# A change to a kernel

A Trainium2 kernel in raw Bass. Each change is traced through the code before it is run; then its result is given, and at the end why.

## The inputs

From the reference program:

~~~python
D_MODEL = 1024
BATCH = 1
SEQ = 512
DEPTH = 1
ROPE_THETA = 500000.0
EPS = 1e-6
Q_BLOCK = 128
NEG = -1e30
MLA_HEADS = 8
MLA_NOPE = 64
MLA_ROPE = 32
MLA_QK = MLA_NOPE + MLA_ROPE
MLA_V = 64
MLA_Q_LORA = 768
MLA_KV_LORA = 256
NSA_HEADS = 8
NSA_KV_GROUPS = 2
NSA_REP = NSA_HEADS // NSA_KV_GROUPS
NSA_HEAD = 64
NSA_ROT = NSA_HEAD // 4
CMP_LEN = 32
CMP_STRIDE = 16
CMP_HIDDEN = 256
SEL_LEN = 64
SEL_TOP = 8
SEL_Q_BLOCK = 64
WINDOW = 256
N_NSA_BRANCH = 3
FORCE_BONUS = 1e4
KV_W = NSA_KV_GROUPS * NSA_HEAD
N_BRANCH = 2
D_FF = -(-8 * D_MODEL // (3 * 256)) * 256
N_MOD = 6
IN_SIZES = (MLA_Q_LORA, MLA_KV_LORA, MLA_ROPE, NSA_HEADS * NSA_HEAD,
            KV_W, KV_W, KV_W, KV_W, KV_W, KV_W,
            NSA_HEADS * N_NSA_BRANCH, D_MODEL, D_MODEL)
D_IN = sum(IN_SIZES)
DEPTH_2 = 2
HEAD_DIM = 64
N_HEADS = D_MODEL // HEAD_DIM
N_HEADS_A = N_HEADS // 4
N_HEADS_B = N_HEADS // 4
N_HEADS_C = N_HEADS - N_HEADS_A - N_HEADS_B
WIDTH_A = N_HEADS_A * HEAD_DIM
def setup_inputs(seed=0):
    out = dict(first_inputs(seed))
    for name, value in second_inputs(seed + 1).items():
        if name != "x":
            out[name + "_2"] = value
    return out
def setup_inputs(seed=0):
    import zlib
    import numpy as np
    out = dict(_drawn_inputs(seed))
    spreads = {}
    factors = {'norm1_gain': 8.0,
     'mla_q_a_gain': 8.0,
     'mla_kv_a_gain': 8.0,
     'mla_q_gain': 8.0,
     'mla_k_gain': 8.0,
     'nsa_q_gain': 8.0,
     'nsa_kc_gain': 8.0,
     'nsa_ks_gain': 8.0,
     'nsa_kw_gain': 8.0,
     'cmp_pos_k': 8.0,
     'cmp_w1_k': 3.048,
     'cmp_w2_k': 3.172,
     'cmp_pos_v': 4.097,
     'norm2_gain': 7.092,
     'g_mix_2': 2.992,
     'lambda_k1_2': 4.108,
     'lambda_q2_2': 2.84,
     'g_diff_2': 42.848,
     'g_ffn_2': 7.945,
     'conv_b_2': 15.498,
     'g_final_2': 22.924}
    for name, (base, spread) in spreads.items():
        noise = np.random.default_rng([zlib.crc32(name.encode()), seed]).standard_normal(out[name].shape)
        drawn = base * np.exp(spread * noise) if base else spread * noise
        out[name] = __import__('jax').numpy.asarray(drawn.astype(out[name].dtype))
    for name, factor in factors.items():
        out[name] = (out[name] * factor).astype(out[name].dtype)
    return out
~~~

## The kernel

This version passes the check below. Parts that the changes do not touch are left out, as marked.

~~~python
import math
from contextlib import ExitStack
import numpy as np
import concourse.bass as bass
from concourse import mybir
D_MODEL, SEQ = 1024, 512
P = 128
KD = D_MODEL // P
TT = SEQ // P
LAYERS = 2
MLA_HEADS, MLA_NOPE, MLA_ROPE, MLA_V = 8, 64, 32, 64
MLA_QK = MLA_NOPE + MLA_ROPE
Q_LORA, KV_LORA = 768, 256
HEADS, GROUPS, HD = 8, 2, 64
# ... lines 15 to 61 left out
def build(nc, xT_d, slabs_d, ada_d, c_d, cols_d, rows_d, consts_d, strips_d, pos_d, cpos_d,
# ... lines 63 to 67 left out
    with ctx:
        def sb(name, shape, dt=f32):
            return ctx.enter_context(nc.sbuf_tensor(name, shape, dt))
        def sem(name):
            return ctx.enter_context(nc.semaphore(name))
# ... lines 73 to 78 left out
        rows = sb("rows", [P, NROW])
        consts = sb("consts", [P, NCONST])
        strip2 = sb("strip2", [P, SEQ])
        mod = sb("mod", [P, N_ADA])
        trig = sb("trig", [P, 2, TT, N_FREQ])
        ctrig = sb("ctrig", [P, 2, ROT // 2])
        posi = sb("posi", [P, 2 * TT + 1], i32)
        stats = sb("stats", [P, 256])
# ... lines 87 to 93 stand in the diff
        def at(name, offset, shape, dt=f32):
            n = 4 * int(np.prod(shape[1:]))
            assert offset + n <= arena_size, (name, offset + n)
            return nc.alloc_sbuf_tensor_at(name, shape, dt, offset=arena_at + offset)
# ... lines 98 to 166 left out
        z2 = at("z2", 32768, [P, 6, TT, 512])
        t4 = at("t4", 81920, [P, KD + 1, SEQ])
        T2 = at("T2", 0, [P, 16, SEQ])
        T2a = at("T2a", 57344, [P, 8, SEQ])
# ... lines 171 to 176 stand in the diff
        diag = at("diag", 116736, [P, P])
        tok = stats[:, 248:252]
        ratio = stats[:, 252:256]
# ... lines 180 to 182 left out
        PS = ctx.enter_context(nc.psum_tensor("PS", [P, 8, 512], f32))
# ... lines 184 to 192 left out
        ident, mean_w = const("ident"), const("mean")
        causal = const("causal")
        halves, quarters = small[:, 32:34], small[:, 34:38]
# ... lines 196 to 212 left out
        banks_drained, bank_done, bank_free = sem("banks_drained"), sem("bank_done"), sem("bank_free")
# ... lines 214 to 236 left out
        q_taken_act, q_taken_dve = sem("q_taken_act"), sem("q_taken_dve")
        kv_done, kv_taken = sem("kv_done"), sem("kv_taken")
        mla_sq, mla_sum, mla_root, mla_inv = sem("mla_sq"), sem("mla_sum"), sem("mla_root"), sem("mla_inv")
# ... lines 240 to 245 stand in the diff
        probsT_ready, copied_act, copied_dve = sem("probsT_ready"), sem("copied_act"), sem("copied_dve")
        pv_done, out_used = sem("pv_done"), sem("out_used")
        stored = sem("stored")
        block = ctx.enter_context(nc.Block())
        @block.sync
        def _(sp):
# ... lines 252 to 254 left out
            def load_slab(slot, n):
                src = slabs_d[n] if isinstance(n, int) else slabs_d[ds(n, 1)].rearrange("o p f -> (o p) f")
                sp.dma_start(raw[:, slot, :], src).then_inc(slab_loaded[slot], 16)
            def load_ada(slot, n, home):
                sp.dma_start(home[:, slot, :], ada_d[n]).then_inc(ada_loaded[slot], 16)
# ... lines 260 to 267 left out
            for dst, src in ((cols[:], cols_d), (consts[:], consts_d)):
                sp.dma_start(dst, src).then_inc(const_loaded, 16)
# ... lines 270 to 272 left out
            for dst, src in ((rows[:], rows_d.partition_broadcast(P)), (strip2[:], strips_d[0]),
# ... lines 274 to 278 left out
                sp.dma_start(dst, src).then_inc(rest_loaded, 16)
# ... lines 280 to 283 left out
            def some_ada(m0, home, first=None):
                for k in range(KD):
                    if m0 + k >= 2:
                        sp.wait_ge(ada_used, m0 + k - 1)
# ... lines 288 to 312 left out
        def _(pool):
# ... lines 314 to 393 left out
        class Place:
            def __init__(self):
                self.meets = self.slab = self.drain = self.norms = self.bank = 0
# ... lines 397 to 399 left out
        def meeting(name, eng, at_):
            def meet(n=1):
                for _ in range(n):
                    at_.meets += 1
                    eng.drain().then_inc(arrived[name], 1)
                    for other in ("pe", "act", "dve"):
                        eng.wait_ge(arrived[other], at_.meets)
            return meet
        def slab_view(t, slot, k, n):
# ... lines 409 to 415 stand in the diff
                self.scores, self.values, self.sums = [], [], []
                for m, jb in enumerate(jobs):
                    self.sums.append([sum(len(x["q"]) for x in jobs[:m]) + c for c in range(len(jb["q"]))])
                    for j in (3, 0, 2, 1):
# ... lines 420 to 447 stand in the diff
            return j == TT - 1 and len(jb["q"]) == 1
        def key_range(job, j):
            lo = max(0, j - 2) if job["window"] else 0
            return lo, j - lo + 1
        def job(q, k, v, out, strip=None, window=False, coef=None, mode="set", turned_by=None):
            return dict(q=q if isinstance(q, tuple) else (q,), k=k, v=v, out=out, strip=strip, window=window, coef=coef, mode=mode, turned_by=turned_by)
# ... lines 454 to 466 left out
        mla_jobs = [job(mla_q[h], mla_k[h], lambda kb, h=h: kv_x[:, kb, h, MLA_QK:],
                        O_mla[:, :, 64 * h:64 * h + 64], causal, turned_by=h + 1) for h in range(MLA_HEADS)]
        mla_turns = []
        for h in range(MLA_HEADS):
            mla_turns.append((lambda tt, h=h: q_m[:, tt, MLA_QK * h:MLA_QK * h + MLA_QK], mla_q[h]))
            mla_turns.append((lambda tt, h=h: kv_x[:, tt, h, 0:MLA_QK], mla_k[h]))
        MLA_STEP0, MLA_STEPS = 30, 3
        ADA_STEPS = [10 + 3 * k for k in range(KD)] + [35 + 4 * k for k in range(KD)]
# ... lines 475 to 493 stand in the diff
        def apart(n, src, slots, slot0, masks):
            parts = [(slots[:, slot0 + i, :], masks[:, i:i + 1]) for i in range(masks.shape[1])]
            return (src, P, parts, []) if n % 2 == 0 else (src, P, [], parts)
        def turned_counts(items):
            out, a, d = [], 0, 0
            for _, _, acts, dves in items:
                a, d = a + len(acts), d + len(dves)
                out.append((a, d))
            return out
# ... lines 503 to 506 left out
        def nsa_parts(n):
            if n < REP:
                return [(qT_u[:, n, :], -HD ** -0.5)] + [(qT_n[:, 2 * n + g, :], halves[:, g:g + 1])
                                                        for g in range(GROUPS)]
# ... lines 511 to 523 stand in the diff
        c_splits = turn_split(lambda tt, i: z[:, 2, tt, 128 * i:128 * i + 128] if i < 4
                              else z[:, 3, tt, 128 * (i - 4):128 * (i - 4) + 128], c_hi, c_lo, 8,
                              [col("q_a", i) for i in range(6)] + [col("kv_a", i) for i in range(2)])
        om_splits = turn_split(lambda tt, i: O_mla[:, tt, 128 * i:128 * i + 128], OmT_hi, OmT_lo, 4)
        on_splits = turn_split(lambda tt, i: O_nsa[:, tt, 128 * i:128 * i + 128], OnT_hi, OnT_lo, 4)
        o2_splits = turn_split(lambda tt, i: O2[:, tt, 128 * i:128 * i + 128], o_hi, o_lo, 8)
        @block.tensor
        def _(pe):
            at_ = Place()
            meet = meeting("pe", pe, at_)
# ... lines 534 to 558 left out
            def part_waits(n=KD):
                base = at_.part
                at_.part += n
                return lambda k: pe.wait_ge(part_low, base + k + 1)
            def slab_tokens(slot, hi, lo, k0, nk, n, banks, halves, start, stop, ready=None,
                            banks_ready=None, between=None):
# ... lines 565 to 597 left out
            def input_tokens(hi, lo, n_chunks, t):
                low0 = KD * (at_.mixes)
                def ready(k):
# ... lines 601 to 609 left out
                def two(i, first):
# ... lines 611 to 656 left out
            def project_ffn(t, mean):
# ... lines 658 to 662 left out
                def one(slot, n, k0, start, stop):
# ... lines 664 to 672 left out
                base, par = at_.slab, at_.slab % 2
# ... lines 674 to 688 left out
            def gates():
                ready, par = part_waits(), at_.slab % 2
                for q in range(4):
                    if q >= 2:
                        pe.wait_ge(turned_dve, at_.turn_d - (2 if q == 2 else 0))
                    feature_slab_fill((par + q) % 2, q, at_.slab + q, g_hi, g_lo, ready if q == 0 else None)
                for q in range(4):
                    pe.wait_ge(banks_drained, at_.drain + q + 1)
# ... lines 697 to 699 left out
            def ffn_up():
                base, par, drained = at_.slab, at_.slab % 2, at_.ffn
                ready = part_waits()
                def pair(i, half, guarded):
# ... lines 704 to 716 left out
            def turn(items, split=False, bank0=0, ready=None):
                counts = None if split else turned_counts(items)
                for n, it in enumerate(items):
                    src, w = it[0], (P if split else it[1])
                    if ready:
                        ready(n)
                    if n >= 8 and split:
                        pe.wait_ge(turned_dve if n % 2 else turned_act,
                                   (at_.turn_d if n % 2 else at_.turn_a) + (n - 8) // 2 + 1)
                    elif n >= 8:
                        _, _, acts, dves = items[n - 8]
                        if acts:
                            pe.wait_ge(turned_act, at_.turn_a + counts[n - 8][0])
                        if dves:
                            pe.wait_ge(turned_dve, at_.turn_d + counts[n - 8][1])
                    for tt in range(TT):
                        last = nc.tensor.transpose(PS[0:w, (bank0 + n) % 8, 128 * tt:128 * tt + 128], src(tt), ident)
                    last.then_inc(turned, 1)
                at_.turn += len(items)
                at_.turn_a += len(items) if split else counts[-1][0]
                at_.turn_d += len(items) if split else counts[-1][1]
# ... lines 738 to 744 stand in the diff
                for m, j, _ in plan.values:
                    if on_vector(jobs[m], j):
                        d += 1
                        copies.append((copied_dve, d))
                    else:
                        a += 1
                        copies.append((copied_act, a))
                    at_.pair += len(jobs[m]["q"]) == 2
                    joined.append(at_.pair)
                n = len(plan.scores)
                for step in range(plan.steps):
                    if step < n:
                        m, c, j, _ = plan.scores[step]
                        lo, nb = key_range(jobs[m], j)
                        if banks_ready:
                            banks_ready(step)
                        if jobs[m]["turned_by"] and step % TT == 0:
                            pe.wait_ge(mla_act, jobs[m]["turned_by"])
                            pe.wait_ge(mla_dve, jobs[m]["turned_by"])
                        if step >= s_banks:
                            pe.wait_ge(scores_masked, g0 + step - s_banks + 1)
# ... lines 766 to 773 stand in the diff
                        if len(jobs[m]["q"]) == 2:
                            pe.wait_ge(combined, joined[v])
                        else:
                            pe.wait_ge(probs_ready, g0 + i + 1)
                        if v >= PT_BANKS:
                            pe.wait_ge(*copies[v - PT_BANKS])
                        for b in range(nb):
# ... lines 781 to 784 left out
                    for v in plan.pvs.get(step, ()):
                        m, j, _ = plan.values[v]
                        lo, nb = key_range(jobs[m], j)
                        pe.wait_ge(*copies[v])
                        if v % TT == 0 and m >= O_BANKS:
                            pe.wait_ge(out_used, m0 + m - O_BANKS + 1)
# ... lines 791 to 811 left out
            def compress_hidden(kv):
                pe.wait_ge(flat_ready, kv + 1)
                pe.wait_ge(cmpw_loaded[kv], 16)
                pe.wait_ge(banks_drained, 2)
# ... lines 816 to 929 left out
            base = at_.turn_d - KD
            for s in range(N_QB):
                pe.wait_ge(slab_split, at_.slab + 1)
                slab_tokens(at_.slab % 2, c_hi, c_lo, 2 * s, 2, Q_LORA, 4, 2, s == 0, s == N_QB - 1,
                            ready=lambda k: pe.wait_ge(turned_dve, base + k + 1),
                            banks_ready=(lambda tt: pe.wait_ge(turned_dve, base + 2 * tt + 2)) if s == 0 else None)
# ... lines 936 to 976 left out
            def on_bank_ready(n):
                pe.wait_ge(banks_drained, at_.drain - (3 if n < 2 else 2))
            turn(on_splits, split=True, ready=on_bank_ready)
            on_turned = at_.turn_d
            def om_bank_ready(b):
                if b < 4:
                    pe.wait_ge(turned_dve, on_turned - 3 + b)
                else:
                    pe.wait_ge(banks_drained, at_.drain - (1 if b < 6 else 0))
# ... lines 986 to 994 left out
                ffn_up()
                project_ffn(t, mean)
            mlp(t4)
# ... lines 998 to 1024 stand in the diff
                order = [i for _, i, _ in O2_TURNS] + [3]
                def o2_banks(b):
                    if b < 3:
                        pe.wait_ge(scores_masked, at_.tile)
                    elif b == 3:
                        pe.wait_ge(turned_dve, base + KD)
# ... lines 1031 to 1033 left out
                    else:
                        pe.wait_ge(out_used, m0 + len(two_jobs))
# ... lines 1036 to 1039 left out
                slab_features(at_.slab % 2, 2, 1024, lambda k: o_hi[:, k, :], lambda k: o_lo[:, k, :],
                              lambda b: b, True, False, ready=lambda k: pe.wait_ge(turned_dve, base + order.index(k) + 1),
                              bank_ready=o2_banks, order=(0, 1, 2, 4, 5, 6, 7, 3), after=last_turn)
                at_.slab += 1
                project(o_hi, o_lo, N_WOUT, lambda k: pe.wait_ge(turned_dve, base + order.index(k) + 1),
# ... lines 1045 to 1049 left out
        def _(act):
            at_ = Place()
            meet = meeting("act", act, at_)
# ... lines 1053 to 1068 left out
            def high_parts(t, hi, shift=None):
                for k in range(KD):
                    act.wait_ge(part_ready, at_.part + k + 1)
                    if shift is None:
                        A(hi[:, k, :], t[:, k, :], ACT.Copy).then_inc(part_hi, 1)
# ... lines 1074 to 1076 left out
            def gained(t, hi, gain):
                A(small[:, 8:9], eps_c, ACT.Sqrt)
                for k in range(KD):
                    act.wait_ge(x_ready, at_.x + k + 1)
                    A(PS[:, k, :] if k in (0, 2, 4) else t[:, k, :], xT[:, k, :], ACT.Square).then_inc(sq_ready, 1)
                    A(hi[:, k, :], xT[:, k, :], ACT.Copy, scale=gain[:, k:k + 1]).then_inc(gain_hi, 1)
# ... lines 1083 to 1087 left out
            def evacuate(dst, n_chunks):
                act.wait_ge(tok_inv, at_.mixes)
                with act.Fori(0, n_chunks // 2) as i:
                    for par in (0, 1):
# ... lines 1092 to 1094 left out
                        last.then_inc(banks_drained, 1)
                at_.slab += 2 * n_chunks
            def turn(items):
                for n, (_, w, acts, _) in enumerate(items):
                    if acts:
                        act.wait_ge(turned, at_.turn + n + 1)
                    for dst, scale in acts:
                        A(dst, PS[0:w, n % 8, :], ACT.Copy, scale=scale).then_inc(turned_act, 1)
                at_.turn += len(items)
            def turn_split_high(items, bank0=0):
                for n, (_, hi, lo, gain) in enumerate(items):
                    act.wait_ge(turned, at_.turn + n + 1)
                    A(hi, PS[:, (bank0 + n) % 8, :], ACT.Copy, scale=1.0 if gain is None else gain).then_inc(turned_act, 1)
# ... lines 1108 to 1110 left out
            def attend(jobs, ring, also=None):
                plan = Plan(jobs)
                g0, v0 = at_.tile, at_.value
                n = len(plan.scores)
                for step in range(plan.steps):
                    if step < n:
                        m, c, j, _ = plan.scores[step]
                        _, nb = key_range(jobs[m], j)
# ... lines 1119 to 1128 stand in the diff
                        m, j, _ = plan.values[v]
                        if on_vector(jobs[m], j):
                            continue
                        _, nb = key_range(jobs[m], j)
                        act.wait_ge(probsT_ready, v0 + v + 1)
                        if v >= PT_SLOTS:
                            act.wait_ge(pv_done, v0 + v - PT_SLOTS + 1)
                        A(turned_slot(ring, v, 128 * nb), PS[:, S_BANKS + v % PT_BANKS, 0:128 * nb],
                          ACT.Copy).then_inc(copied_act, 1)
                at_.tile += n
                at_.value += len(plan.values)
                at_.map += len(jobs)
# ... lines 1141 to 1149 left out
            def take(c, bank0, n):
                act.wait_ge(slab_used, n)
                A(z[:, c, :, :], PS[:, bank0:bank0 + 4, :], ACT.Copy).then_inc(banks_drained, 1)
# ... lines 1153 to 1159 left out
            A(c_stage[:, :, :, 1, :], staged, ACT.Copy).then_inc(stage_ready, 1)
# ... lines 1161 to 1163 left out
            for n in (0, 2):
                act.wait_ge(cmp_turned, n + 1)
                A(c_kT[:, n, :], PS[:, n, :], ACT.Copy).then_inc(cmp_act, 1)
# ... lines 1167 to 1172 left out
            A(stats[:, 0:40], stats[:, 0:40], ACT.Sqrt, scale=1.0 / HD, bias=eps_c).then_inc(heads_root, 1)
# ... lines 1174 to 1282 left out
            for q in range(N_GATE):
                act.wait_ge(slab_used, at_.slab + q + 1)
                A(gate[:, 2 * q:2 * q + 2, :], PS[:, 2 * (q % 4):2 * (q % 4) + 2, :],
                  ACT.Sigmoid).then_inc(banks_drained, 1)
            turn_split_high(on_splits)
            for k in range(KD):
                act.wait_ge(part_ready, at_.part + k + 1)
                A(m_hi[:, k, :], PS[:, k, :] if k < 2 else mrg[:, k, :], ACT.Copy).then_inc(part_hi, 1)
            at_.part += KD
            at_.slab += N_GATE + N_OM + N_ON + N_WOUT
            def mlp(layer):
# ... lines 1294 to 1300 left out
                def one(i, half, b):
# ... lines 1302 to 1318 left out
                    A(a_hi[:, fi, :], g.unsqueeze(1), ACT.Copy).then_inc(act_hi_ready, 1)
# ... lines 1320 to 1327 left out
                if layer is not None:
                    at_.conv += FB
            mlp(None)
            act.dma_start(strip2[:], strips_d[1]).then_inc(strip_loaded, 16)
            for layer in range(LAYERS):
# ... lines 1333 to 1356 stand in the diff
                mlp(layer)
            norm(t3, None)
            meet()
        @block.vector
        def _(dve):
            at_ = Place()
            meet = meeting("dve", dve, at_)
# ... lines 1364 to 1391 left out
            def banks(use):
                for b in range(8):
                    if b < 7:
                        dve.wait_ge(bank_done, at_.bank + b + 1)
# ... lines 1396 to 1399 left out
            def residual(n, t, factor=None, gained=None):
# ... lines 1401 to 1407 left out
                def use(k):
# ... lines 1409 to 1414 left out
                    if k in (3, 5, 7):
                        pair = k - 3
# ... lines 1417 to 1435 left out
            def turn(items):
                for n, (_, w, _, dves) in enumerate(items):
                    if dves:
                        dve.wait_ge(turned, at_.turn + n + 1)
                    for dst, scale in dves:
                        V.tensor_scalar(dst, PS[0:w, n % 8, :], scale, None, ALU.mult).then_inc(turned_dve, 1)
                at_.turn += len(items)
            def turn_split_low(items, bank0=0):
                for n, (_, hi, lo, gain) in enumerate(items):
                    dve.wait_ge(turned_act, at_.turn_a + n + 1)
                    V.scalar_tensor_tensor(out=lo, in0=PS[:, (bank0 + n) % 8, :], scalar=1.0 if gain is None else gain,
                                           in1=hi.bitcast(f32), op0=ALU.mult, op1=ALU.subtract
                                           ).then_inc(turned_dve, 1)
                at_.turn += len(items)
                at_.turn_a += len(items)
            def turn_counted(items):
                turn(items)
                at_.turn_a += turned_counts(items)[-1][0]
# ... lines 1454 to 1481 left out
            def attend(jobs, ring, s_banks=S_BANKS, also=None):
                plan = Plan(jobs)
                g0, v0 = at_.tile, at_.value
                n = len(plan.scores)
                for step in range(plan.steps):
                    if step < n:
# ... lines 1488 to 1505 stand in the diff
                        m, j, _ = plan.values[v]
                        if not on_vector(jobs[m], j):
                            continue
                        _, nb = key_range(jobs[m], j)
                        dve.wait_ge(probsT_ready, v0 + v + 1)
                        if v >= PT_SLOTS:
                            dve.wait_ge(pv_done, v0 + v - PT_SLOTS + 1)
                        V.tensor_copy(turned_slot(ring, v, 128 * nb),
                                      PS[:, S_BANKS + v % PT_BANKS, 0:128 * nb]).then_inc(copied_dve, 1)
                    for v in plan.takes.get(step, ()):
# ... lines 1516 to 1532 stand in the diff
                if jb["coef"] is not None:
                    then(V.tensor_tensor(inv, inv, jb["coef"], ALU.mult))
                o = PS[:, 6 + m % O_BANKS, 0:TT * HD].rearrange("p (t d) -> p t d", t=TT)
                by = inv.unsqueeze(2).to_broadcast([P, TT, HD])
                if jb["mode"] == "set":
                    V.tensor_tensor(jb["out"], o, by, ALU.mult)
                    dve.drain().then_inc(out_used, 1)
                else:
                    for tt in range(TT):
                        V.scalar_tensor_tensor(out=jb["out"][:, tt, :], in0=o[:, tt, :], scalar=inv[:, tt:tt + 1],
                                               in1=jb["out"][:, tt, :], op0=ALU.mult, op1=ALU.add)
                    dve.drain().then_inc(out_used, 1)
# ... lines 1545 to 1658 left out
            mn, sums = stats[:, 64:96], stats[:, 96:128]
# ... lines 1660 to 1769 left out
            def mlp(layer):
# ... lines 1771 to 1775 left out
                def one(i, half, b):
# ... lines 1777 to 1820 left out
            for layer in range(LAYERS):
                at_.slab += N_IN2
                drained = N_IN // 2 + 1 + N_GATE + 6 * layer
                for chunk, parts in enumerate((((0, 8, DIFF), (256, 8, DIFF)), ((256, 4, HD),), ((0, 4, HD),),
                                               ((0, 8, HD),), ((0, 8, HD),))):
                    dve.wait_ge(banks_drained, drained + chunk + 1)
# ... lines 1827 to 1833 left out
                    if chunk == 3:
                        for i, (a, b) in enumerate((("lq1", "lk1"), ("lq2", "lk2"))):
                            then(V.tensor_tensor_reduce(out=lam_junk[:], in0=row(a, layer * DIFF, DIFF),
# ... lines 1837 to 1844 stand in the diff
                    dve.wait_ge(strip_loaded, 16)
                def o2_low(n, i):
                    dve.wait_ge(turned_act, at_.turn_a + n + 1)
                    V.tensor_tensor(o2_splits[i][2], PS[:, 3, :], o2_splits[i][1].bitcast(f32), ALU.subtract
                                    ).then_inc(turned_dve, 1)
                def o2_also(step):
                    if step == DIFF_SUM:
                        dve.wait_ge(diff_sq, layer + 1)
                        V.tensor_reduce(out=stats[:, 0:16], in_=sq_2[:].rearrange("p (a d) -> p a d", d=HD), op=ALU.add,
                                        axis=AX.X).then_inc(diff_sum, 1)
                    if step == DIFF_SCALE:
                        dve.wait_ge(diff_root, layer + 1)
                        then(V.reciprocal(stats[:, 0:16], stats[:, 0:16]))
                        then(V.tensor_scalar(stats[:, 0:16], stats[:, 0:16], 1.0 - LAM_INIT[layer], None, ALU.mult))
# ... lines 1859 to 1868 stand in the diff
                residual(N_WOUT, t3)
                mlp(layer)
            norm(t3, None, None, col("final", 0, KD))
            meet()
# ... lines 1873 to 1911 left out
    for layer in range(LAYERS):
# ... lines 1913 to 1957 left out
~~~

## The check

Each version is built for the chip and then run in the instruction-level simulator with its race detector on. The run must end, and the outputs must be finite and agree with the reference within bounds. A version can fail by a data race, a semaphore race, a deadlock, NaN or inf, wrong values, a read of memory that it has not written, or a refusal by the build. The simulator fills memory that was never written with NaN and refuses most reads of bytes that still belong to an earlier tile. The race detector takes semaphore waits and drains, with what follows from them, as order. Queue order serves between TensorE's matmuls and transposes, except in the row-tile case below; on another engine it does not order a compute instruction's write after an earlier compute instruction's read, whatever the distance. It also counts as data races, when nothing orders them, two engines on one PSUM bank and 32-partition quadrant, reads included; two matmuls from different row tiles of one tiling mode into one bank and quadrant; and two Pool instructions in which different Q7 cores both read or both write the same 16 partitions, the cores being counted from each operand's start partition. A wait on an engine's compute instruction covers its earlier compute instructions. Most reads of SBUF or PSUM bytes last written under another tensor's name are refused, padding included.

## Change 1, to the kernel above

~~~diff
--- before.py
+++ after.py
@@ -87,7 +87,7 @@
         small = sb("small", [P, 64])
         zero_c = sb("zero_c", [P, 2])
         negmax = sb("negmax", [P, 8])
-        rowsum = sb("rowsum", [P, 4, TT])
+        rowsum = sb("rowsum", [P, 8, TT])
         arena_at = -(-nc.sbuf_base // 32) * 32
         arena_size = 122880
         sb("arena", [P, arena_size // 4])
@@ -171,6 +171,7 @@
         T2b = aux[:].rearrange("p a (b s) -> p (a b) s", s=SEQ)
         ring_2 = at("ring_2", 81920, [P, 9, SEQ])
         ring_x = at("ring_x", 32768, [P, 4, SEQ])
+        ring_y = at("ring_y", 116736, [P, 3, SEQ])
         rope_2 = at("rope_2", 81920, [P, 4, 512])
         O2 = at("O2", 100352, [P, TT, D_MODEL])
         lam_junk = at("lam_junk", 120832, [P, DIFF])
@@ -240,6 +241,7 @@
         mla_q_ready, mla_k_ready = sem("mla_q_ready"), sem("mla_k_ready")
         mla_turned, mla_act, mla_dve = sem("mla_turned"), sem("mla_act"), sem("mla_dve")
         attended, combined = sem("attended"), sem("combined")
+        lam_ready = sem("lam_ready")
         turned = sem("turned")
         turned_act, turned_dve = sem("turned_act"), sem("turned_dve")
         scores_ready, scores_masked, probs_ready = sem("scores_ready"), sem("scores_masked"), sem("probs_ready")
@@ -409,7 +411,7 @@
             return t[:, slot, 0:k * n].rearrange("p (k n) -> p k n", k=k)
         TURN_LAG, PAIR_LAG, COMBINE_LAG = 3, 5, 2
         S_BANKS, PT_BANKS, O_BANKS = 4, 2, 2
-        M_SLOTS, P_SLOTS, PT_SLOTS = 2, 4, 3
+        M_SLOTS, P_SLOTS, PT_SLOTS, P_PAIRS = 2, 4, 3, 10
         FILL = (6, 1, 1, 1, 1)
         class Plan:
             def __init__(self, jobs):
@@ -420,28 +422,38 @@
                         for c in range(len(jb["q"])):
                             self.scores.append((m, c, j, len(self.values)))
                         self.values.append((m, j, len(self.scores) - 1))
-                n = len(self.scores)
                 self.slots, self.before, last = [], [], {}
+                self.masks, self.masked_before, last_mask = [], [], {}
                 for i, (m, c, j, v) in enumerate(self.scores):
-                    slot = i % (2 * P_SLOTS if len(jobs[m]["q"]) == 2 else P_SLOTS)
+                    pair = len(jobs[m]["q"]) == 2
+                    slot = i % (P_PAIRS if pair else P_SLOTS)
                     self.slots.append(slot)
                     self.before.append(last.get(slot))
                     last[slot] = v
+                    slot = i % (M_SLOTS + 1 if pair else M_SLOTS)
+                    self.masks.append(slot)
+                    self.masked_before.append(last_mask.get(slot))
+                    last_mask[slot] = i
                 self.turns, self.pvs, self.takes, self.joins = {}, {}, {}, {}
                 turn = 0
                 for v, (m, j, i) in enumerate(self.values):
-                    pair = len(jobs[m]["q"]) == 2
-                    turn = max(turn, i + (PAIR_LAG if pair else TURN_LAG))
+                    if len(jobs[m]["q"]) == 2:
+                        i2 = i + (2 if v % 2 == 0 else 0)
+                        turn = max(turn, i2 + PAIR_LAG + v % 2)
+                        if v % 2:
+                            self.joins[i2 + COMBINE_LAG] = v
+                    else:
+                        turn = max(turn, i + TURN_LAG)
                     self.turns.setdefault(turn, []).append(v)
                     self.pvs.setdefault(turn + 2, []).append(v)
                     self.takes.setdefault(turn + 3, []).append(v)
-                    if pair:
-                        self.joins.setdefault(i + COMBINE_LAG, []).append(v)
                 self.steps = turn + 4
-        def masked_slot(ring, u, n):
-            return ring[0][:, u % M_SLOTS, 0:n]
+        def masked_slot(ring, slot, n):
+            return ring[0][:, slot, 0:n] if slot < M_SLOTS else ring[2][:, 0, 0:n]
         def probs_slot(ring, slot, n):
-            return ring[0][:, M_SLOTS + slot, 0:n] if slot < P_SLOTS else ring[1][:, slot - P_SLOTS, 0:n]
+            if slot < P_SLOTS:
+                return ring[0][:, M_SLOTS + slot, 0:n]
+            return ring[1][:, slot - P_SLOTS, 0:n] if slot < 2 * P_SLOTS else ring[2][:, 1 + slot - 2 * P_SLOTS, 0:n]
         def turned_slot(ring, u, n):
             return ring[0][:, M_SLOTS + P_SLOTS + u % PT_SLOTS, 0:n]
         def on_vector(jb, j):
@@ -475,19 +487,20 @@
         mla_step = {MLA_STEP0 + MLA_STEPS * n: n for n in range(2 * MLA_HEADS)}
         two_jobs = []
         for h in range(4):
+            two_jobs.append(job(T2[:, 12 + h, :], T2b[:, h // 2, :],
+                                lambda kb, h=h: z2[:, 2, kb, 256 + 64 * h:320 + 64 * h],
+                                O2[:, :, 512 + 64 * h:576 + 64 * h], causal))
+        for h in range(4):
             two_jobs.append(job((T2a[:, 2 * h, :], T2a[:, 2 * h + 1, :]), T2b[:, 2 + h // 2, :],
                                 lambda kb, h=h: z2[:, 1, kb, 64 * h:64 * h + 64],
                                 O2[:, :, 768 + 64 * h:832 + 64 * h], causal))
-        for h in range(4):
-            two_jobs.append(job(T2[:, 12 + h, :], T2b[:, h // 2, :],
-                                lambda kb, h=h: z2[:, 2, kb, 256 + 64 * h:320 + 64 * h],
-                                O2[:, :, 512 + 64 * h:576 + 64 * h], causal))
         for h in range(8):
             two_jobs.append(job(T2[:, h, :], T2[:, 8 + h // 2, :],
                                 lambda kb, h=h: z2[:, 5, kb, 64 * h:64 * h + 64],
                                 O2[:, :, 64 * h:64 * h + 64], strip2[:]))
-        DIFF_SQ, DIFF_SUM, DIFF_ROOT, DIFF_SCALE = 41, 44, 46, 48
-        O2_TURNS = [(51, 6, 4), (54, 7, 4), (57, 4, 6), (60, 5, 8), (64, 0, 10), (72, 1, 12), (80, 2, 14)]
+        PAIRS_AT = 16
+        DIFF_SQ, DIFF_SUM, DIFF_ROOT, DIFF_SCALE = 58, 60, 62, 64
+        O2_TURNS = [(56, 4, 2), (59, 5, 4), (63, 0, 10), (67, 6, 8), (70, 7, 8), (73, 1, 12), (80, 2, 14)]
         o2_step = {step: n for n, (step, _, _) in enumerate(O2_TURNS)}
         def whole(n, src, w, dst, scale):
             return (src, w, [(dst, scale)], []) if n % 2 == 0 else (src, w, [], [(dst, scale)])
@@ -511,13 +524,16 @@
             return [(kT_n[:, n - REP, :], 1.0)]
         def two_src(chunk, at0):
             return lambda tt: z2[:, chunk, tt, at0:at0 + 128]
-        two_turns = [apart(i, two_src(3, 128 * i), T2, 2 * i, halves) for i in range(4)]
-        two_turns += [whole(i, two_src(4, 128 * i), P, T2[:, 8 + i, :], 1.0) for i in range(4)]
-        two_turns += [apart(i, two_src(1, 256 + 128 * i), T2, 12 + 2 * i, halves) for i in range(2)]
+        two_turns = [apart(i, two_src(1, 256 + 128 * i), T2, 12 + 2 * i, halves) for i in range(2)]
         two_turns += [whole(i, two_src(2, 128 * i), P, T2b[:, i, :], 1.0) for i in range(2)]
+        for i in range(4):
+            two_turns += [apart(i, two_src(3, 128 * i), T2, 2 * i, halves),
+                          whole(i + 1, two_src(4, 128 * i), P, T2[:, 8 + i, :], 1.0)]
         two_turns += [apart(i, two_src(0, 128 * i), T2a, 4 * i, quarters) for i in range(2)]
         two_turns += [whole(i, two_src(0, 256 + 128 * i), P, T2b[:, 2 + i, :], 1.0) for i in range(2)]
-        two_turn_chunk = [3] * 4 + [4] * 4 + [1] * 2 + [2] * 2 + [0] * 4
+        two_turn_chunk = [1, 1, 2, 2] + [3, 4] * 4 + [0] * 4
+        HEAD = 4
+        turn_step = {step: HEAD + n for n, step in enumerate((0, 1, 2, 3, 4, 5, 6, 7, 9, 11, 13, 14))}
         def turn_split(src, hi, lo, n, gains=None):
             return [(lambda tt, i=i: src(tt, i), hi[:, i, :], lo[:, i, :], gains[i] if gains else None)
                     for i in range(n)]
@@ -738,7 +754,7 @@
             def release_clock(n):
                 for _ in range(n):
                     nc.tensor.matmul(PS[:, 7, :], ident, causal, start=True, stop=True)
-            def attend(jobs, ring, s_banks=S_BANKS, banks_ready=None, also=None):
+            def attend(jobs, ring, s_banks=S_BANKS, banks_ready=None, also=None, fill=FILL):
                 plan = Plan(jobs)
                 g0, v0, m0, p0 = at_.tile, at_.value, at_.map, at_.pair
                 copies, a, d, joined = [], at_.acopies, at_.dcopies, []
@@ -766,8 +782,8 @@
                         nc.tensor.matmul(PS[:, step % s_banks, 0:128 * nb], jobs[m]["q"][c][:, 128 * j:128 * j + 128],
                                          jobs[m]["k"][:, 128 * lo:128 * (lo + nb)], start=True, stop=True
                                          ).then_inc(scores_ready, 1)
-                    if TURN_LAG <= step < TURN_LAG + len(FILL):
-                        release_clock(FILL[step - TURN_LAG])
+                    if TURN_LAG <= step < TURN_LAG + len(fill):
+                        release_clock(fill[step - TURN_LAG])
                     for v in plan.turns.get(step, ()):
                         m, j, i = plan.values[v]
                         lo, nb = key_range(jobs[m], j)
@@ -998,27 +1014,45 @@
             for layer in range(LAYERS):
                 input_tokens(f_hi, f_lo, 6, t4)
                 at_.x += KD
-                def two_ready(n):
+                counts = turned_counts(two_turns)
+                turn0, a0, d0 = at_.turn, at_.turn_a, at_.turn_d
+                def two_turned(n):
+                    pe.wait_ge(turned_act, a0 + counts[n - 1][0])
+                    pe.wait_ge(turned_dve, d0 + counts[n - 1][1])
+                def two_transpose(n, bank):
                     pe.wait_ge(rotated, 5 * layer + two_turn_chunk[n] + 1)
-                    if n in (0, 4):
-                        pe.wait_ge(banks_drained, at_.drain - (1 if n == 0 else 0))
-                turn(two_turns, ready=two_ready)
-                meet()
+                    for tt in range(TT):
+                        last = nc.tensor.transpose(PS[:, bank, 128 * tt:128 * tt + 128], two_turns[n][0](tt), ident)
+                    last.then_inc(turned, 1)
+                pe.wait_ge(banks_drained, at_.drain - 1)
+                for n in range(HEAD):
+                    two_transpose(n, n)
+                at_.turn += len(two_turns)
+                at_.turn_a, at_.turn_d = a0 + counts[-1][0], d0 + counts[-1][1]
+                def two_operands(step):
+                    if step == 0:
+                        two_turned(HEAD)
+                    if step == TURN_LAG:
+                        pe.wait_ge(banks_drained, at_.drain)
+                    if step == PAIRS_AT:
+                        two_turned(len(two_turns))
                 m0, base, act0 = at_.map, at_.turn_d, at_.turn_a
                 def o2_transpose(n):
                     _, i, maps = O2_TURNS[n] if n < KD - 1 else (0, 3, 16)
                     pe.wait_ge(out_used, m0 + maps)
-                    if i == 6:
+                    if i >= 6:
                         pe.wait_ge(diff_ready, layer + 1)
-                    if n > 0:
-                        pe.wait_ge(turned_dve, base + n)
+                    pe.wait_ge(turned_dve, base + n)
                     for tt in range(TT):
                         last = nc.tensor.transpose(PS[:, 3, 128 * tt:128 * tt + 128], o2_splits[i][0](tt), ident)
                     last.then_inc(turned, 1)
                 def o2_also(step):
+                    if step in turn_step:
+                        two_turned(turn_step[step])
+                        two_transpose(turn_step[step], 3)
                     if step in o2_step:
                         o2_transpose(o2_step[step])
-                attend(two_jobs, (ring_2, ring_x), s_banks=3, also=o2_also)
+                attend(two_jobs, (ring_2, ring_x, ring_y), s_banks=3, banks_ready=two_operands, also=o2_also, fill=())
                 at_.turn += KD
                 at_.turn_a += KD
                 at_.turn_d += KD
@@ -1119,10 +1153,11 @@
                         act.wait_ge(scores_masked, g0 + step + 1)
                         if plan.before[step] is not None:
                             act.wait_ge(probsT_ready, v0 + plan.before[step] + 1)
-                        A(probs_slot(ring, plan.slots[step], 128 * nb), masked_slot(ring, step, 128 * nb), ACT.Exp,
+                        A(probs_slot(ring, plan.slots[step], 128 * nb),
+                          masked_slot(ring, plan.masks[step], 128 * nb), ACT.Exp,
                           scale=-1.0,
                           bias=negmax[:, step % 8:step % 8 + 1],
-                          accum_out=rowsum[:, plan.sums[m][c] % 4, j:j + 1]).then_inc(probs_ready, 1)
+                          accum_out=rowsum[:, plan.sums[m][c] % 8, j:j + 1]).then_inc(probs_ready, 1)
                     if also:
                         also(step)
                     for v in plan.turns.get(step, ()):
@@ -1333,24 +1368,34 @@
                 gained(t4, f_hi, col("mix", layer * KD, KD))
                 evacuate(lambda c, tt: z2[:, ds(c, 1), tt, :], 6)
                 act.wait_ge(lam_summed, layer + 1)
-                A(small[:, 4:6], small[:, 4:6], ACT.Exp)
-                turn(two_turns)
-                meet()
+                A(small[:, 4:6], small[:, 4:6], ACT.Exp).then_inc(lam_ready, 1)
+                turn0 = at_.turn
+                def two_taken(n):
+                    _, _, acts, _ = two_turns[n]
+                    if acts:
+                        act.wait_ge(turned, turn0 + n + 1)
+                    for dst, scale in acts:
+                        A(dst, PS[:, n if n < HEAD else 3, :], ACT.Copy, scale=scale).then_inc(turned_act, 1)
+                for n in range(HEAD):
+                    two_taken(n)
+                at_.turn += len(two_turns)
                 m0 = at_.map
                 def o2_high(n, i):
                     act.wait_ge(turned, at_.turn + n + 1)
                     A(o2_splits[i][1], PS[:, 3, :], ACT.Copy).then_inc(turned_act, 1)
                 def o2_also(step):
                     if step == DIFF_SQ:
-                        act.wait_ge(out_used, m0 + 4)
+                        act.wait_ge(out_used, m0 + 8)
                         A(sq_2[:], O2[:, :, 768:1024], ACT.Square).then_inc(diff_sq, 1)
                     if step == DIFF_ROOT:
                         act.wait_ge(diff_sum, layer + 1)
                         A(stats[:, 0:16], stats[:, 0:16], ACT.Sqrt, scale=1.0 / HD, bias=eps_c).then_inc(diff_root, 1)
+                    if step - 1 in turn_step:
+                        two_taken(turn_step[step - 1])
                     if step - 1 in o2_step:
                         n = o2_step[step - 1]
                         o2_high(n, O2_TURNS[n][1])
-                attend(two_jobs, (ring_2, ring_x), also=o2_also)
+                attend(two_jobs, (ring_2, ring_x, ring_y), also=o2_also)
                 o2_high(KD - 1, 3)
                 at_.turn += KD
                 at_.slab += N_WOUT
@@ -1488,18 +1533,17 @@
                         m, c, j, _ = plan.scores[step]
                         _, nb = key_range(jobs[m], j)
                         dve.wait_ge(scores_ready, g0 + step + 1)
-                        if step >= M_SLOTS:
-                            dve.wait_ge(probs_ready, g0 + step - M_SLOTS + 1)
-                        V.tensor_tensor_reduce(out=masked_slot(ring, step, 128 * nb),
+                        if plan.masked_before[step] is not None:
+                            dve.wait_ge(probs_ready, g0 + plan.masked_before[step] + 1)
+                        V.tensor_tensor_reduce(out=masked_slot(ring, plan.masks[step], 128 * nb),
                                                in0=PS[:, step % s_banks, 0:128 * nb],
                                                in1=jobs[m]["strip"][:, SEQ - 128 * nb:SEQ], scale=1.0, scalar=NEG,
                                                op0=ALU.add, op1=ALU.min,
                                                accum_out=negmax[:, step % 8:step % 8 + 1]).then_inc(scores_masked, 1)
-                    for v in plan.joins.get(step, ()):
-                        m, j, i = plan.values[v]
-                        _, nb = key_range(jobs[m], j)
-                        dve.wait_ge(probs_ready, g0 + i + 1)
-                        join(ring, plan, m, j, i, nb)
+                    if step in plan.joins:
+                        v = plan.joins[step]
+                        dve.wait_ge(probs_ready, g0 + plan.values[v][2] + 1)
+                        join(ring, plan, jobs, v)
                     if also:
                         also(step)
                     for v in plan.turns.get(step, ()):
@@ -1516,17 +1560,24 @@
                         if v % TT == TT - 1:
                             m = plan.values[v][0]
                             dve.wait_ge(pv_done, v0 + v + 1)
-                            finish(jobs[m], m, plan.sums[m][0] % 4)
+                            finish(jobs[m], m, plan.sums[m][0] % 8)
                 at_.tile += n
                 at_.value += len(plan.values)
                 at_.map += len(jobs)
-            def join(ring, plan, m, j, i, nb):
-                one, two = (rowsum[:, plan.sums[m][c] % 4, j:j + 1] for c in (0, 1))
-                r = ratio[:, i % 4:i % 4 + 1]
+            def join(ring, plan, jobs, v):
+                m = plan.values[v][0]
+                sel = slice(0, 4, 3) if v % 4 == 1 else slice(1, 3)
+                one, two = (rowsum[:, plan.sums[m][c] % 8, sel] for c in (0, 1))
+                r = ratio[:, v % 4 - 1:v % 4 + 1]
                 then(V.reciprocal(r, two))
                 then(V.scalar_tensor_tensor(out=r, in0=r, scalar=lam_c, in1=one, op0=ALU.mult, op1=ALU.mult))
-                a, b = (probs_slot(ring, plan.slots[i - 1 + c], 128 * nb) for c in (0, 1))
-                V.scalar_tensor_tensor(out=b, in0=b, scalar=r, in1=a, op0=ALU.mult, op1=ALU.add).then_inc(combined, 1)
+                for u in (v - 1, v):
+                    _, j, i = plan.values[u]
+                    _, nb = key_range(jobs[m], j)
+                    a, b = (probs_slot(ring, plan.slots[i - 1 + c], 128 * nb) for c in (0, 1))
+                    by = r[:, 1:2] if j > 1 else r[:, 0:1]
+                    V.scalar_tensor_tensor(out=b, in0=b, scalar=by, in1=a, op0=ALU.mult, op1=ALU.add
+                                           ).then_inc(combined, 1)
             def finish(jb, m, of):
                 inv = stats[:, 216 + 4 * (m % 2):220 + 4 * (m % 2)]
                 then(V.reciprocal(inv, rowsum[:, of, :]))
@@ -1837,8 +1888,20 @@
                                                         in1=row(b, layer * DIFF, DIFF), scale=1.0, scalar=0.0,
                                                         op0=ALU.mult, op1=ALU.add, accum_out=small[:, 4 + i:5 + i]))
                         dve.drain().then_inc(lam_summed, 1)
-                turn_counted(two_turns)
-                meet()
+                counts = turned_counts(two_turns)
+                turn0 = at_.turn
+                def two_taken(n):
+                    _, _, _, dves = two_turns[n]
+                    if dves:
+                        dve.wait_ge(turned, turn0 + n + 1)
+                    for dst, scale in dves:
+                        V.tensor_scalar(dst, PS[:, n if n < HEAD else 3, :], scale, None, ALU.mult
+                                        ).then_inc(turned_dve, 1)
+                for n in range(HEAD):
+                    two_taken(n)
+                at_.turn += len(two_turns)
+                at_.turn_a += counts[-1][0]
+                dve.wait_ge(lam_ready, layer + 1)
                 then(V.tensor_tensor(lam_c, small[:, 5:6], small[:, 4:5], ALU.subtract))
                 then(V.tensor_scalar(lam_c, lam_c, LAM_INIT[layer], None, ALU.subtract))
                 if layer == 0:
@@ -1859,10 +1922,12 @@
                         scale_heads(O2[:, :, 768:1024].rearrange("p t (h d) -> p t h d", d=HD), stats[:, 0:16],
                                     row("diff", layer * HD, HD))
                         dve.drain().then_inc(diff_ready, 1)
+                    if step - 1 in turn_step:
+                        two_taken(turn_step[step - 1])
                     if step - 2 in o2_step:
                         n = o2_step[step - 2]
                         o2_low(n, O2_TURNS[n][1])
-                attend(two_jobs, (ring_2, ring_x), s_banks=3, also=o2_also)
+                attend(two_jobs, (ring_2, ring_x, ring_y), s_banks=3, also=o2_also)
                 o2_low(KD - 1, 3)
                 at_.turn += KD
                 at_.turn_a += KD
~~~

### Trace

1. The hunks in order.
 - `rowsum` grows from [P,4,TT] to [P,8,TT], 64 bytes more per partition.
 - New `ring_y` at arena offset 116736, [P,3,SEQ], 6144 bytes. New semaphore `lam_ready`.
 - `Plan`: 10 pair slots, three mask slots for pairs, joins by two values.
 - `two_jobs` reordered: 4 singles, 4 pairs, 8 singles. `two_turns` reordered, 16 items, HEAD = 4, and the rest go into attend through `turn_step`, PSUM bank 3.
 - PE: `two_operands`, `two_transpose`, both meets removed. ACT and DVE: `two_taken`, `lam_ready`, `masked_slot` by plan, `finish` modulo 8, a joint `join`.

2. Space. `ring_y` ends at 116736+6144 = 122880, equal to `arena_size`, so the assert in `at` holds. Among the neighbours there: `diag` at 116736 (512 bytes), `lam_junk` at 120832 and `O2` at 100352 with 4·1024·4 = 16384 bytes, ending at 116736. `O2` ends exactly where `ring_y` starts. `ring_2` spans 81920 to 100352. `lam_junk` (DIFF wide) lies in `ring_y` slot 2, which spans 120832 to 122880.

3. Who reads `lam_junk` under its own name? It is only a discard output of DVE. The DVE writes it at chunk 3, and drains. The next access to those bytes is ACT's Exp into `ring_y` slot 2, pair slot 9. ACT first waits `scores_masked`, a later DVE increment, so it is ordered. In layer 1 `lam_junk` is written after layer 0's probabilities were read by PE transposes; DVE then waits many PE results. It closes.

4. Step counts. Singles: 4 jobs × 4 = 16 scores, steps 0–15. Pairs: 4 × 4 × 2 = 32, steps 16–47. Singles: 32, steps 48–79. Values: 0–15, 16–31, 32–63. `PAIRS_AT = 16` matches. Even v pairs with v+1; order j is (3,0,2,1).
 Single v, i=v: turn v+3, up to 18 for v=15. Pair v=16: scores 16,17, i=17, i2=19, turn max(18,24)=24. v=17: i=19, turn 19+5+1=25; join at 21. v=18: i=21, turn 28; v=19: i=23, turn 29, join 25. The last pair v=31: i=47, turn 53, join 49. Then v=32: i=48, turn max(53,51)=53. So turns at 53: v=31,32,33,34 (i=50 → 53). v=35: 54. Thus `turns[53]` holds four values.

5. Does the burst at 53 deadlock? PE at step 53 transposes v=31, 32 with `copies[v-2]`, that is copies[29],[30]; then v=33 needs copies[31], v=34 needs copies[32]. Values 31 and 32 are transposed earlier in the same step, and ACT and DVE at step 53 copy them, ACT after Exp of step 53, whose score is issued earlier by PE. The copies wait `pv_done` for v-3: v=34 needs pv 31, at PE step turn+2 = 55. ACT copying v=34 waits for pv 31, which PE does at step 55; PE at steps 54 and 55 must not need ACT beyond that. PE step 54: scores 54, with `scores_masked` for step 51, met. Turn v=35 at 54 waits copies[33]; copy 33 waits pv_done of v=30. v=30: i=45, i2=47, turn 52, pv 54. PE order within a step: score, turns, then pvs. At step 54 the turn v=35 waits copies[33], which needs pv 30, done by pvs[54] after turns in the same step.

6. That would be a cycle, so the wait values need exact counting. The copying engine: `if v >= PT_SLOTS: act.wait_ge(pv_done, v0 + v - PT_SLOTS + 1)`. For v=33 this is v0+31, so values 0..30 must be done, and v=30 is included. PE does pv 30 in `plan.pvs`, keyed `turn + 2`. The turn of v=30: even, m=7, scores start at 16+2·14=44; v=30 has scores 44,45, so i=45; i2=47; turn=max(prev,47+5+0)=52. Its pvs step is 54. The PE loop prints `for v in plan.turns.get(step, ())` first and `for v in plan.pvs.get(step, ())` after it.

7. Is v=35 in step 54? v=32 is the first value of the first late single job, score 48, i=48, TURN_LAG 3: max(53,51)=53. v=33: i=49, 52→53. v=34: i=50, 53. v=35: i=51, 54. Yes. Before its transposes PE runs `if v >= PT_BANKS: pe.wait_ge(*copies[v - PT_BANKS])`, copies[33].

8. At step 53 already: turn v=33 waits copies[31] and v=34 waits copies[32]. Copy 31 waits pv_done of v=28: m=7, i=41, i2=43, turn 48, pv 50, done. Copy 32 waits pv 29: i=43, i2=43, turn 43+5+1=49, pv 51, done. So step 53 passes. At step 54, copies[33] needs pv 30.

9. Could copies[33] have a count already passed by others? `copies` counts are per engine: v=33 is the j=0 value, and `on_vector` returns `j == TT - 1 and len(q) == 1`. v=33 goes to ACT, so the count is a exactly at its own copy; ACT copies run in order, so the wait is met only when copy 33 completed. Copy 33 follows `act.wait_ge(pv_done, v0+31)`.

10. Is `pv_done` incremented once per value in v order? The deciding lines 791 onward are left out, but ahead of `finish` DVE waits `pv_done, v0 + v + 1`, matching one increment per value. PE queue order puts pv 30 after turn 35.

11. Does the older plan show the same pattern where pairs meet singles? There pairs came first: last pair v=15, i=31, turn 36; v=14: i=29, turn 34, pv 36. v=16: i=32, turn 36; 17: 36; 18: 37; 19: 38. At step 37, v=18 waits copy 16, which needs pv 13, done at 35. At 36, v=17 waits copy 15, pv 12. At 38, v=19 waits copy 17, needing pv 14 at 36. So it ran with margin, and the rule is live: the turn for v needs pv(v-5) strictly earlier than its step. Now turn(35)=54 and pv(30)=54: the margin is lost.

12. Recheck elsewhere for confirmation: v=34 at 53 needs pv 29 at 51, fine. v=36: i=52, turn 55, needs pv 31 at 55: also equal, the same trap. v=35's case is first. Inside the pairs, turn 25 (v=17) needs pv 12 (turn 15, pv 17): fine.

13. Other places. Mask slots at the single/pair border use `masked_before`, and probability slots use `before`. `rowsum` has 8 slots against late finishes. `lam_ready` orders ACT's Exp before `lam_c`. `two_taken` bank 3 is waited through `two_turned` at each next transpose. Nothing there fails earlier.

14. Weighing. PE stands at step 54 on copies[33]; ACT stands on pv_done of value 30; value 30's matmul is behind PE's wait. No other engine increments either count, so the hang holds on every schedule. The forecast is a deadlock in the first layer of the attention.

Verdict before the run: it deadlocks (chance of passing: 6 in 100).

### Result

The version deadlocked.

~~~text
DeadlockException: Deadlock detected!
simulate(): machine quiescent with 16 timeline(s) still parked — deadlock:
  Core 0: PE waits for ACT, ACT waits for PE.
  The program has branches, so an instruction said to be still to come may never run.
  Core 0: PE is stuck at I-5175 (Matmult, kernel.py:797): copied_act (Sem219) is 98 and must be >= 99. ACT I-10213 (Activation, kernel.py:1171) would add 1, but comes 2 instructions after I-10210, where ACT is stuck; 77 more instructions would add to it.
  Core 0: ACT is stuck at I-10210 (Activation, kernel.py:1156): probsT_ready (Sem218) is 128 and must be >= 129. PE I-5178 (Matmult, kernel.py:797) would add 1, but comes 3 instructions 
~~~

## Trying a fix

PE needs `copied_act` 99; ACT needs `probsT_ready` 129; the message is cut after that. With 24 jobs likely before this attention, these are the copy of value 30 and the transposes of value 32. ACT's Exp at step 52 reuses slot 0 of score 48, value 32. `self.turns` holds value 31 until 47+5+1 = 53, and `max` holds 32 there too. PE's transposes of 32 need `copies[30]`, which ACT makes after that Exp, in step 52. The new pair lag ahead of singles with `P_SLOTS` = 4 set this off. The trace's cycle, `copies[33]` against `pv_done` of 30, is a different, later one with the same root. A repair must turn the last pair by 51. Wider late slots could meet `o_hi` or `o_lo`, whose places are left out, so the lag is the place.

~~~diff
--- before.py
+++ after.py
@@ -410,5 +410,5 @@
         def slab_view(t, slot, k, n):
             return t[:, slot, 0:k * n].rearrange("p (k n) -> p k n", k=k)
-        TURN_LAG, PAIR_LAG, COMBINE_LAG = 3, 5, 2
+        TURN_LAG, PAIR_LAG, COMBINE_LAG = 3, 3, 2
         S_BANKS, PT_BANKS, O_BANKS = 4, 2, 2
         M_SLOTS, P_SLOTS, PT_SLOTS, P_PAIRS = 2, 4, 3, 10
~~~

Values 30 and 31 turn at 50 and 51, after their join at 49; values 32 to 35 turn at 51, 52, 53 and 54. Exp 52 then needs a turn of step 51, which needs the copy of step 50. Value 30 is multiplied at 52, before `copies[33]` is needed at 54. No memory or count changes. The risk is a second fault later, in the O2 turns or in layer 1 without the meets; most counts there recount cleanly. Chance of passing: 77 in 100.

The patched version passed the check.

The run confirms that lowering `PAIR_LAG` to 3 lets the check pass; it was not run on a chip. It cures the fault: value 32 turns at 51, before Exp 52. Given up are two steps of lag between a join and its turns. "A repair must turn the last pair by 51" is too strict: with a lag of 4, values 31 and 32 turn at 52, after copy 30 at 51, so no cycle closes (not run). The job count and the `o_hi` overlap rest on left-out lines.

## Why change 1 failed

The deciding rule is in `Plan`: the turn that frees a probability slot must not wait on a copy that ACT issues after the Exp which reuses the slot. In the kernel before the change, score 36 reused value 16's slot, turned at 36, and copy 14 came at 34. A chip would hang too, since the waits can never be met.

The trace in hindsight. It reached the outcome by a wrong cause: it blamed `pv_done` of value 30 at step 54.

Step 8, "So step 53 passes", is false: PE stops there on `copies[30]`. Step 13, "Nothing there fails earlier", is false: `plan.before[52]` is 32, turned at 53. Step 14, "PE stands at step 54 on copies[33]; ACT stands on pv_done of value 30": it is step 53, `copies[30]`, and `probsT_ready`. Step 11, "pv 13, done at 35": i=27, turn 32, so 34.

The cycle of steps 5 to 7 does follow from the printed order, but would be met later (not run). The patched version lacks it: value 35 turns at 54, after pv 30 at 52. Step 10 rested on left-out lines. Step 1, "both meets removed", is miscounted: the diff removes three `meet()` calls, one on each of PE, ACT and DVE.

To carry over. When a plan delays some transposes, recompute for each later score the step that frees its probability slot, and check that the freeing transpose does not wait on a copy that the same engine issues after that score's Exp.
